# A change to a kernel

A Trainium2 kernel in raw Bass. Each change is traced through the code before it is run; then its result is given, and at the end why.

## The inputs

From the reference program:

~~~python
D_MODEL = 1024
BATCH = 1
SEQ = 256
DEPTH = 1
N_HEADS = 8
QK_NOPE_DIM = 64
QK_ROPE_DIM = 32
V_HEAD_DIM = 64
Q_LORA_RANK = 256
KV_LORA_RANK = 256
ROPE_THETA = 10000.0
ATTN_WIDTH = N_HEADS * V_HEAD_DIM
Q_BLOCK = 128
FOURIER_GROUPS = 8
FOURIER_GROUP_DIM = 64
FOURIER_WIDTH = FOURIER_GROUPS * FOURIER_GROUP_DIM
N_BRANCHES = 2
N_EXPERT_GROUPS = 4
EXPERTS_PER_GROUP = 8
N_EXPERTS = N_EXPERT_GROUPS * EXPERTS_PER_GROUP
TOP_K_INNER = 2
D_EXPERT = 256
N_ADA = 6
EPS = 1e-6
IN_SIZES = (Q_LORA_RANK, KV_LORA_RANK, QK_ROPE_DIM, FOURIER_WIDTH, N_BRANCHES * D_MODEL)
IN_SPLITS = tuple(int(v) for v in np.cumsum(IN_SIZES)[:-1])
IN_COLS = int(sum(IN_SIZES))
DEPTH_2 = 2
GRID_W = 64
CTX_LEN = 256
HEAD_DIM = 64
NA_HEADS = D_MODEL // 2 // HEAD_DIM
NA_WIN_ROWS = 8
NA_WIN_COLS = 16
DIFF_HEAD_DIM = 64
DIFF_V_DIM = 2 * DIFF_HEAD_DIM
DIFF_HEADS = D_MODEL // 2 // DIFF_V_DIM
NA_WIDTH = NA_HEADS * HEAD_DIM
DIFF_QK_WIDTH = DIFF_HEADS * 2 * DIFF_HEAD_DIM
N_MOD = 9
def setup_inputs(seed=0):
    out = dict(first_inputs(seed))
    for name, value in second_inputs(seed + 1).items():
        if name != "x":
            out[name + "_2"] = value
    return out
def setup_inputs(seed=0):
    import zlib
    import numpy as np
    out = dict(_drawn_inputs(seed))
    spreads = {}
    factors = {'g_norm_mix': 8.0,
     'g_q_lat': 8.0,
     'g_kv_lat': 8.0,
     'b_gates': 8.0,
     'g_norm_ffn': 2.821,
     'b_router_group': 6.133,
     'b_router_expert': 8.0,
     'na_rpb_2': 6.134}
    for name, (base, spread) in spreads.items():
        noise = np.random.default_rng([zlib.crc32(name.encode()), seed]).standard_normal(out[name].shape)
        drawn = base * np.exp(spread * noise) if base else spread * noise
        out[name] = __import__('jax').numpy.asarray(drawn.astype(out[name].dtype))
    for name, factor in factors.items():
        out[name] = (out[name] * factor).astype(out[name].dtype)
    return out
~~~

## The kernel

This version passes the check below. Parts that the changes do not touch are left out, as marked.

~~~python
import concourse.bass as bass
from concourse import mybir
from contextlib import ExitStack
import numpy as np
P = 128
D = 1024
KD = D // P
S = 256
TB = S // P
EPS = 1e-6
H1, NOPE, ROPE, VD = 8, 64, 32, 64
QKD = NOPE + ROPE
# ... lines 13 to 71 left out
def build(nc, pages, mpages, acts, vecs, mbias, small):
# ... lines 73 to 75 left out
    with ctx:
        def sb(name, shape, dt=f32):
            return ctx.enter_context(nc.sbuf_tensor(name, shape, dt))
# ... lines 79 to 88 left out
        HT = sb("HT", [P, KD, S])
# ... lines 90 to 103 left out
        ONES = sb("ONES", [P, P])
# ... lines 105 to 216 left out
        PS = [ctx.enter_context(nc.psum_tensor(f"bank{b}", [P, 512], f32)) for b in range(8)]
        ACC, GU, MODB, MISC = (0, 1, 2, 3), (4, 5), 6, 7
# ... lines 219 to 225 left out
        s_tile = sem("tile_done")
        s_fa = sem("act_read_tile")
# ... lines 228 to 312 left out
        tile("ss1", 1, (MISC,), "act")
# ... lines 314 to 323 left out
        tile("ss6", 1, (MISC,), "act")
# ... lines 325 to 350 left out
        for a in range(DF_N + 3):
# ... lines 352 to 359 left out
            if a >= 3 and (a - 3) % 2 == 1:
                tile(f"od{(a - 3) // 2}", 1, (MISC,), "dve")
        tile("sssub", 2, (0, 1), None, own=None, free=lambda i: (sem("sub_norm"), i + 1))
        tile("aout", 4, (2, 3, 4, 5), "dve", PA["aout"])
        tile("ss7", 1, (MISC,), "act")
        sums("acc_01", PA["ff01"] + FF_UNITS * UNIT_PAGES - 1)
        tile("ss8", 1, (MISC,), "act")
        sums("acc_10", PA["ff10"] + FF_UNITS * UNIT_PAGES - 1)
        tile("ss9", 1, (MISC,), "act")
# ... lines 369 to 373 left out
        tile("ss10", 1, (MISC,), "act")
        sums("acc_11", PA["ff11"] + FF_UNITS * UNIT_PAGES - 1)
        tile("ss11", 1, (MISC,), "act")
        prev_free, last = {}, {}
        for key in order:
            b, _, rel = tiles[key]
            prev_free[key] = last.get(b)
            last[b] = rel
        def bank(name, i=0):
            return PS[tiles[name, i][0]]
# ... lines 384 to 391 left out
        NORMS = [
            (HT, "y", "g_mix", 0, ADA + 8, ADA, 0),
            (HT, "x", "g_ffn", 0, ADA + 32, ADA + 24, 0),
            (CT, "yc", "norm_g", 0, MOD0 + 8, MOD0, 1),
            (HT, "h", "g_fin1", 0, FIN + 8, FIN, 0),
            (HT, "y", "norm_g", 0, MOD0 + 8, MOD0, 0),
            (CT, "yc", "norm_g", 8, MOD0 + 32, MOD0 + 24, 1),
            (HT, "y", "norm_g", 8, MOD0 + 32, MOD0 + 24, 0),
            (HT, "y", "norm_g", 16, MOD0 + 56, MOD0 + 48, 0),
            (HT, "y", "norm_g", 24, MOD1 + 8, MOD1, 0),
            (HT, "y", "norm_g", 32, MOD1 + 32, MOD1 + 24, 0),
            (HT, "y", "norm_g", 40, MOD1 + 56, MOD1 + 48, 0),
            (HT, None, "g_fin2", 0, None, None, 0),
# ... lines 405 to 408 left out
        TAIL = {"ff01": 8, "ff10": 9, "ff11": 11}
# ... lines 410 to 441 left out
        def _(sp):
# ... lines 443 to 525 left out
        def _(pool):
# ... lines 527 to 537 left out
            link(p_.tensor_copy(AK[:, 0, :], POSI))
            link(p_.tensor_scalar(ANG[:, 0, :], AK[:, 0, :], INVF[:, 0:1], None, ALU.mult))
            link(p_.tensor_copy(ANG[:, 1, :], ANG[:, 0, :]))
            MAGIC = 1.5 * 2.0 ** 23
            link(p_.tensor_scalar(AK[:, 0, :], ANG[:, 0, :], 1.0 / (2.0 * np.pi), 0.25, ALU.mult, ALU.add))
            link(p_.tensor_scalar(AK[:, 1, :], ANG[:, 1, :], 1.0 / (2.0 * np.pi), None, ALU.mult))
            link(p_.tensor_scalar(AK, AK, MAGIC, None, ALU.add))
            link(p_.tensor_scalar(AK, AK, MAGIC, None, ALU.subtract))
            two_pi = 2.0 * np.pi
            parts = []
            left = two_pi
            for scale in (2.0 ** 5, 2.0 ** 13, 2.0 ** 21):
                part = np.round(left * scale) / scale
                parts.append(float(part))
                left -= part
            parts.append(float(np.float32(left)))
            for part in parts:
                link(p_.tensor_scalar(CSA, AK, -part, None, ALU.mult))
                link(p_.tensor_tensor(ANG, ANG, CSA, ALU.add))
            link(p_.tensor_scalar(ANG[:, 0, :], ANG[:, 0, :], float(np.pi / 2), None, ALU.add))
            PI = float(np.nextafter(np.float32(np.pi), np.float32(0)))
            p_.tensor_scalar(ANG, ANG, PI, -PI, ALU.min, ALU.max).then_inc(sem("ang"), 1)
            def ring(p0, n):
                with pool.Fori(0, n // SLOTS) as i:
                    for q in range(SLOTS):
                        rest(p0 + q, i)
                for p in range(p0 + n // SLOTS * SLOTS, p0 + n):
                    rest(p)
            ring(0, PA["ctx_ff"])
            p_.iota(IOTA, [[1, P]], base=0, channel_multiplier=0, allow_small_or_imprecise_dtypes=True)
            p_.iota(PIDX, [[0, 1]], base=0, channel_multiplier=1, allow_small_or_imprecise_dtypes=True)\
                .then_inc(sem("iota"), 1)
            for u in range(2, NUNIT):
                for part in range(2):
                    if (u, part) not in BY_POOL:
                        continue
                    pool.wait_ge(s_mhi, 2 * u + part + 1)
                    if u < NUNIT - 1:
                        p_.tensor_tensor(PAIRL[u % 2][:, part].rearrange("p k n -> p (k n)"), expert_raw(u, part),
                                         PAIRH[u % 2][:, part, :].bitcast(f32), ALU.subtract).then_inc(s_mlo, 1)
                        continue
                    for h, low in enumerate(low_parts(u, part)):
                        half = slice(h * PAGE // 2, (h + 1) * PAGE // 2)
                        last = p_.tensor_tensor(low.rearrange("p k n -> p (k n)"), expert_raw(u, part)[:, half],
                                                PAIRH[u % 2][:, part, half].bitcast(f32), ALU.subtract)
                    last.then_inc(s_mlo, 1)
            pool.wait_ge(s_gu, NUNIT)
            ring(PA["ctx_ff"], RPAGES - PA["ctx_ff"])
        @block.tensor
        def _(pe):
            mm = nc.tensor.matmul
            def mm3(out, w, x, start, stop):
                mm(out, w[0], x[0], start=start, stop=False, skip_group_check=True)
                mm(out, w[0], x[1], start=False, stop=False, skip_group_check=True)
                return mm(out, w[1], x[0], start=False, stop=stop, skip_group_check=True)
            def mm3x(out, x, w, start, stop):
                mm(out, x[0], w[0], start=start, stop=False, skip_group_check=True)
                mm(out, x[1], w[0], start=False, stop=False, skip_group_check=True)
                return mm(out, x[0], w[1], start=False, stop=stop, skip_group_check=True)
            def arrived(p, i=0):
                pe.wait_ge(s_lo, i * 2 * UNIT_PAGES + (p + 1))
                return WH[:, p % SLOTS, :], WL[:, p % SLOTS, :]
            def shaped(pair, pattern, **sizes):
                return [x.rearrange(pattern, **sizes) for x in pair]
            def mod_product(m, i=0, nv=1):
                pe.wait_ge(s_macc, i * 2 + (m + 1))
                if m:
                    pe.wait_ge(s_modev, i * 2 + m)
                for b in range(2):
                    for vi in range(nv):
                        last = mm(PS[MODB][:, S + 2 * b + vi:S + 2 * b + vi + 1], MACC[:, m % 2, vi, b * P:(b + 1) * P],
                                  ONES[:, 0:1], start=True, stop=True, skip_group_check=True)
                last.then_inc(s_modp, 1)
            def norm_chunk(n, c):
                ps = opened(pe, f"ss{n}") if c == 0 else bank(f"ss{n}")
                pe.wait_ge(s_sq, NCH * n + c + 1)
                for k in (2 * c, 2 * c + 1):
                    last = mm(ps[:, 0:S], ONES[:], XR[:, k, :], start=(k == 0), stop=(k == KD - 1), skip_group_check=True)
                if c == NCH - 1:
                    last.then_inc(s_tile, 1)
# ... lines 618 to 623 stand in the diff
                return tile_page(ps, x, w, lambda k: pe.wait_ge(s_yf, KD * n + k + 1), lambda k: y_ready(n, k))
            def tile_page(ps, x, w, high, low):
                for k in range(KD):
                    high(k)
                    for h in range(2):
                        o = ps[:, h * S:(h + 1) * S]
                        mm(o, w(0, k, h), x[0][:, k, :], start=(k == 0 and h == 0), stop=False, skip_group_check=True)
                        mm(o, w(1, k, h), x[0][:, k, :], start=False, stop=False, skip_group_check=True)
                    low(k)
                    for h in range(2):
                        last = mm(ps[:, h * S:(h + 1) * S], w(0, k, h), x[1][:, k, :], start=False, stop=(k == KD - 1),
                                  skip_group_check=True)
                return last
            def linear(p, ps, x, ready=None, k_tiles=KD, wcol=FU, off=0, inc=True):
                w = shaped([a[:, 0:k_tiles * wcol] for a in arrived(p)], "p (k n) -> p k n", k=k_tiles)
                for b in range(2):
                    c = off + b * P
                    for k in range(k_tiles):
                        if ready is not None and b == 0:
                            ready(k)
                        last = mm3(ps[:, b * S:(b + 1) * S], [a[:, k, c:c + P] for a in w], [a[:, k, :] for a in x],
                                   k == 0, k == k_tiles - 1)
                if inc:
                    last.then_inc(s_page, 1)
                return last
            Y, YC = (YH, YL), (YCH, YCL)
            def ff_pass(name, norm_of, between=()):
                p0, u0, n, src, acc, parts = PASSES[name]
                x = OPERANDS[src]
                tail = TAIL[name] if name in TAIL else None
                before(acc)
                for b in GU:
                    rel = last_read[b]
                    if rel is not None:
                        pe.wait_ge(*rel)
                def unit(u, i, vectors):
                    p, U = p0 + UNIT_PAGES * u, u0 + u
                    for j in range(2):
                        w = shaped(arrived(p + j, i), "p (k g n) -> p k g n", k=KD, g=2)
                        pe.wait_ge(s_hid, i * 4 + (2 * U + j + 1))
                        if u == 0 and j == 0:
                            first_page(norm_of, PS[GU[j]], x, lambda a, k, g: w[a][:, k, g, :]).then_inc(s_page, 1)
                            if name == "ctx_ff":
                                last_scatter()
                            continue
                        for g in range(2):
                            for k in range(KD):
                                last = mm3(PS[GU[j]][:, g * S:(g + 1) * S], [a[:, k, g, :] for a in w],
                                           [a[:, k, :] for a in x], k == 0, k == KD - 1)
                        last.then_inc(s_page, 1)
                    if vectors:
                        for at_unit, ss in MID_NORM[name]:
                            if u >= at_unit:
                                pe.wait_ge(*tiles[ss, 0][2])
                        mod_product(MOD_AT[name] + u - 1, i, len(vectors[1]))
                    w = shaped(arrived(p + 2, i), "p (j n) -> p j n", j=2)
                    def down(b, j):
                        if u == 0 and j == 0 and b % 2 == 0:
                            opened(pe, acc, b // 2)
                        return mm3(PS[ACC[b // 2]][:, (b % 2) * S:(b % 2 + 1) * S],
                                   [a[:, j, b * P:(b + 1) * P] for a in w], (HH[:, j, :], HL[:, j, :]),
                                   u == 0 and j == 0 and b % 2 == 0, True)
                    for j in range(2):
                        pe.wait_ge(s_hid, i * 4 + (2 * U + j + 3))
                        for b in range(KD):
                            last = down(b, j)
                            if u == n - 1 and j == 1 and b % 2 and b < KD - 1:
                                last.then_inc(s_tile, 1)
# ... lines 692 to 697 stand in the diff
                last_read.clear()
                for b in range(8):
                    last_read[b] = None
                for key in order:
                    if key[0] == name:
                        break
                    last_read[tiles[key][0]] = tiles[key][2]
            pe.wait_ge(sem("ones"), 1)
            def row_sum(j):
                pe.wait_ge(sem(f"first_in_{BY_PE[j]}"), 16)
                for k in range(KD):
                    last = mm(PS[1 + j][0:1, 0:FU], CA[:, k, 0:1], FIRST[BY_PE[j]][:, k, :], start=(k == 0), stop=(k == KD - 1))
                last.then_inc(sem("row_summed"), 1)
            def row_turn(j):
                pe.wait_ge(sem("row_copied") if j < 3 else sem("last_row_copied"), j + 1 if j < 3 else 1)
                for b in range(2):
                    c = S + 2 * BY_PE[j] + b
                    last = mm(PS[MODB][:, c:c + 1], ROWS[j][:, b * P:(b + 1) * P], ONES[0:1, 0:1], start=True, stop=True,
                              skip_group_check=True)
                return last
            def column_sum(j):
                pe.wait_ge(sem("first_summed"), j + 1)
                for b in range(2):
                    c = S + 2 * BY_DVE[j] + b
                    mm(PS[MODB][:, c:c + 1], MACC[:, j // 2, j % 2, b * P:(b + 1) * P], ONES[:, 0:1], start=True, stop=True,
                       skip_group_check=True)
            pe.wait_ge(sem("silu_c"), 1)
            row_sum(0)
            row_sum(1)
            norm(0)
            row_sum(2)
            column_sum(0)
            column_sum(1)
            row_turn(0)
            row_turn(1)
            row_sum(3)
            column_sum(2)
            row_turn(2)
            column_sum(3)
            row_turn(3).then_inc(s_modp, len(FIRST))
            w = shaped(arrived(PA["win_q"]), "p (k n) -> p k n", k=KD)
            first_page(0, opened(pe, "q"), Y, lambda a, k, h: w[a][:, k, h * P:(h + 1) * P]).then_inc(s_page, 1)
            linear(PA["win_kv"], opened(pe, "kv"), Y)
            mod_product(8)
            pe.wait_ge(sem("in_small"), 16 * N_SMALL)
            pe.wait_ge(s_xs, KD)
            ps = opened(pe, "kr")
            for k in range(KD):
                last = mm(ps[NOPE:QKD, 0:S], WKR[:, k, :], XS[:, k, :], start=(k == 0), stop=(k == KD - 1))
            last.then_inc(s_tile, 1)
            ps = opened(pe, "sslat")
            pe.wait_ge(sem("lat_sq"), 2)
            for t in range(2):
                for k in range(KL):
                    last = mm(ps[:, t * S:(t + 1) * S], ONES[:], XR[:, t * KL + k, :], start=(k == 0), stop=(k == KL - 1))
            last.then_inc(s_tile, 1)
            mod_product(9)
            linear(PA["win_f"], opened(pe, "f", 0), Y)
            linear(PA["win_f"] + 1, opened(pe, "f", 1), Y)
            ps = opened(pe, "rotk")
            pe.wait_ge(sem("kr_sin"), 1)
            mm(ps[NOPE:QKD, 0:S], ROTA[NOPE:QKD, NOPE:QKD], KS[NOPE:QKD, :], start=True, stop=True).then_inc(s_tile, 1)
            def gate(q):
                linear(G_AT[q], opened(pe, f"g{q}"), Y)
            def up_query(t):
                w = shaped([a[:, 0:KL * H1 * QKD] for a in arrived(UP_AT["uq"])], "p (k h n) -> p k h n", k=KL, h=H1)
                ps = opened(pe, f"qh{t}")
                for hh in range(2):
                    for k in range(KL):
                        last = mm3(ps[0:QKD, hh * S:(hh + 1) * S], [a[:, k, 2 * t + hh, :] for a in w],
                                   [a[:, k, :] for a in YC], k == 0, k == KL - 1)
                last.then_inc(s_tile if t < 3 else s_page, 1)
            def up_key(t):
                w = shaped([a[:, 0:KL * H1 * NOPE] for a in arrived(UP_AT["uk"])], "p (k h n) -> p k h n", k=KL, h=H1 // 2)
                ps = opened(pe, f"kh{t}")
                for hh in range(2):
                    for k in range(KL):
                        last = mm3(ps[:, hh * S:(hh + 1) * S], [a[:, k, 2 * t + hh, :] for a in w],
                                   [a[:, KL + k, :] for a in YC], k == 0, k == KL - 1)
                last.then_inc(s_tile if t < 1 else s_page, 1)
# ... lines 778 to 821 left out
            def pv1(h):
# ... lines 823 to 827 left out
                for kb in range(TB):
                    last = mm(ps[o:o + VD, 0:S], V1[:, kb, h * VD:(h + 1) * VD], PT1[:, h % 2, kb, :],
                              start=(kb == 0), stop=(kb == TB - 1), skip_group_check=True)
# ... lines 831 to 888 left out
            def logits():
                ps = opened(pe, "rt")
                for k in range(KD):
                    pe.wait_ge(s_yf, KD + k + 1)
                    last = mm(ps[0:NG + NEXP, 0:S], WRT[:, k, :], XS[:, k, :], start=(k == 0), stop=(k == KD - 1),
                              skip_group_check=True)
# ... lines 895 to 901 left out
            def turn_tokens(a):
                t, n = a // 2, a % 2
                for k in range(4):
                    last = nc.tensor.transpose(PS[1 + a][:, k * P:(k + 1) * P], XS[:, 4 * n + k, t * P:(t + 1) * P], IDENT[:])
                last.then_inc(sem("tokens_turned"), 1)
            def ranks():
                pe.wait_ge(sem("rt_gd"), 1)
                pe.wait_ge(sem("triangle"), 1)
                ps = PS[SPARE]
                mm(ps[:, 0:2 * NG], TRI, OH.rearrange("p t g -> p (t g)"), start=True, stop=False, skip_group_check=True)
                mm(ps[:, NG:2 * NG], ONES[:], OH[:, 0, :], start=False, stop=True, skip_group_check=True)
                mm(ps[:, 2 * NG:3 * NG], ONES[:], OH[:, 0, :], start=True, stop=False, skip_group_check=True)
                mm(ps[:, 2 * NG:3 * NG], ONES[:], OH[:, 1, :], start=False, stop=True, skip_group_check=True)\
                    .then_inc(sem("ranked"), 1)
            def gather(j, r):
                ps = PS[GATE_UP[1]] if j == 0 and r == 1 else PS[SPARE]
# ... lines 918 to 923 left out
                for k in range(4):
                    for t in range(TB):
                        last = mm(ps[:, k * P:(k + 1) * P], YT[:, t, (4 * r + k) * P:(4 * r + k + 1) * P], EM[:, t, :],
                                  start=(t == 0), stop=(t == TB - 1), skip_group_check=True)
                last.then_inc(s_gat, 1)
            def aux(j):
                ps = PS[TURN if j == 0 else SPARE]
# ... lines 931 to 936 left out
                for t in range(TB):
                    last = mm(ps[:, S:S + NE8], EM[:, t, :], CW8[:, t, :], start=(t == 0), stop=(t == TB - 1),
                              skip_group_check=True)
                last.then_inc(s_aux, 1)
            def to_tokens(ps, j, r):
                for b in range(2):
                    k = 2 * r + b
                    mm(ps[:, b * S:(b + 1) * S], OSH[:, k * P:(k + 1) * P], ET[:, j % 2, :], start=True, stop=False,
                       skip_group_check=True)
                    last = mm(ps[:, b * S:(b + 1) * S], OSL[:, k * P:(k + 1) * P], ET[:, j % 2, :], start=False, stop=True,
                              skip_group_check=True)
                return last
            def scatter(j, r):
# ... lines 950 to 954 left out
                to_tokens(PS[SPARE], j, r).then_inc(s_sct, 1)
# ... lines 956 to 960 left out
            def gate_up(u, ks):
                ps, x = PS[GATE_UP[u % 2]], (XGH[u // NE8 % 2], XGL[u // NE8 % 2])
# ... lines 963 to 972 left out
                for k in ks:
# ... lines 974 to 976 left out
                    else:
                        mm(out, xh, hi[:, k, :, :], start=(k == 0), stop=False, skip_group_check=True)
                        mm(out, xl, hi[:, k, :, :], start=False, stop=False, skip_group_check=True)
                        for part in range(2):
                            last = mm(out[:, part, :], xh, low_of(u, part, k), start=False, stop=(k == KD - 1),
                                      skip_group_check=True)
                if KD - 1 in ks:
                    last.then_inc(s_gu, 1)
            def early_gate_up(u, part):
                ps, x = PS[GATE_UP[u % 2]], (XGH[0], XGL[0])
# ... lines 987 to 1003 left out
            def turn_hid(u):
# ... lines 1005 to 1008 left out
                for j in range(2):
                    last = nc.tensor.transpose(PS[TURN][:, j * P:(j + 1) * P], HID[:, j, :], IDENT[:])
                last.then_inc(s_gturn, 1)
            def down(u):
# ... lines 1013 to 1017 left out
                for j in range(2):
                    for n in range(2):
                        last = mm(PS[OUT[n]][:, :], HTT[:, j, :], w[:, j * D + n * 512:j * D + n * 512 + 512],
                                  start=(u % NE8 == 0 and j == 0), stop=(u % NE8 == NE8 - 1 and j == 1), skip_group_check=True)
# ... lines 1022 to 1094 left out
            for a in range(NA_N + 3):
# ... lines 1096 to 1107 left out
                if a >= 3:
                    b = a - 3
                    h, qb = b // TB, b % TB
                    if qb == 1:
# ... lines 1112 to 1118 left out
                        for kt in range(NKT):
                            last = mm(ps[o:o + HD, 0:S], VA[:, kt, h * HD:(h + 1) * HD], PT2[:, h % 2, kt, :],
                                      start=(kt == 0), stop=(kt == NKT - 1), skip_group_check=True)
# ... lines 1122 to 1131 left out
                if c == 0:
                    last.then_inc(s_tile, 1)
            pe.wait_ge(sem("in_mid"), 16 * N_MID)
            for q in range(2):
                linear(PA["proj_b"] + q, opened(pe, f"qb{q}"), Y)
            turned2(0)
            key2(0, 0)
            turned2(1)
            key2(0, 1)
            key2(1, 0)
            turned2(2)
            key2(1, 1)
            turned2(3)
            mod_product(MOD_AT["mixer"] + 2)
            value(PA["proj_b"] + 4, opened(pe, "vb0", 0), Y, None)
            value(PA["proj_b"] + 4, opened(pe, "vb0", 1), YC, s_page)
            value(PA["proj_b"] + 5, opened(pe, "vb1x"), Y, s_tile)
            mod_product(MOD_AT["mixer"] + 3)
            def subnorm_sum(t):
                ps = opened(pe, "sssub", t)
                pe.wait_ge(sem("sub_sq"), t + 1)
                for c in range(4):
                    last = mm(ps[:, c:c + 1], XR[:, 2 * t + c // TB, c % TB * P:(c % TB + 1) * P], ONES[:, 0:1],
                              start=True, stop=True, skip_group_check=True)
                last.then_inc(s_tile, 1)
            for a in range(DF_N + 3):
                if a < DF_N:
                    h, qb = a // TB, a % TB
                    if a == 0:
                        pe.wait_ge(sem("rope2"), 1)
                        pe.wait_ge(s_fa, tiles["kbc1", 0][2][1])
                    for mp in range(2):
                        o = HD * mp
                        ps = opened(pe, f"sd{2 * a + mp}")
                        mm(ps[:, :], QA[o:o + HD, h, qb * P:(qb + 1) * P], KA[o:o + HD, h, :],
                           start=True, stop=True).then_inc(s_tile, 1)
                if a == 1:
                    value(PA["proj_b"] + 5, opened(pe, "vb1c"), YC, s_page)
                if 2 <= a < DF_N + 2:
                    turn2(f"ptd{a - 2}", "pn3", a - 2, PROBD[(a - 2) % 3][:, 0, :])
                if a >= 3:
                    b = a - 3
                    h, qb = b // TB, b % TB
                    if qb == 1:
                        if h == 0:
                            pe.wait_ge(s_fd, tiles["vb1c", 0][2][1])
                        ps = opened(pe, f"od{h}")
                        pe.wait_ge(sem("pt3"), b + 1)
                        for kt in range(NKT):
                            last = mm(ps[:, 0:S], VA[:, kt, h * P:(h + 1) * P], PT2[:, h % 2, kt, :],
                                      start=(kt == 0), stop=(kt == NKT - 1))
                        last.then_inc(s_tile, 1)
                if a == DF_N + 2:
                    subnorm_sum(0)
            def subnorm_spread(t):
                pe.wait_ge(sem("sub_diagonal"), t + 1)
                mm(bank("sssub", t)[:, :], ONES[:], RT[:], start=True, stop=True, skip_group_check=True)\
                    .then_inc(sem("sub_spread"), 1)
            def out_half(q, half):
                w = shaped(arrived(PA["aout"] + q), "p (k n) -> p k n", k=KD)
                ps = opened(pe, "aout", q) if half == 0 else bank("aout", q)
                for b in range(2):
                    for k in range(4 * half, 4 * half + 4):
                        if half and q == 0 and b == 0:
                            pe.wait_ge(sem("sub_norm"), (k - 4) // 2 + 1)
                        last = mm3(ps[:, b * S:(b + 1) * S], [a[:, k, b * P:(b + 1) * P] for a in w],
                                   [a[:, k, :] for a in Y], k == 0 and b == 0, k == KD - 1)
                if half:
                    last.then_inc(s_page, 1)
            pe.wait_ge(sem("na_split"), 1)
            out_half(0, 0)
            subnorm_spread(0)
            subnorm_sum(1)
            out_half(1, 0)
            subnorm_spread(1)
            out_half(2, 0)
            for q in range(4):
                if q == 3:
                    out_half(3, 0)
                out_half(q, 1)
# ... lines 1212 to 1217 stand in the diff
                ps = opened(pe, f"cg{q}")
                if q == 0:
                    w = shaped(arrived(PA["cin"]), "p (k n) -> p k n", k=KD)
                    first_page(9, ps, Y, lambda a, k, h: w[a][:, k, h * P:(h + 1) * P]).then_inc(s_page, 1)
                else:
                    linear(PA["cin"] + 2 * q, ps, Y)
                linear(PA["cin"] + 2 * q + 1, opened(pe, f"ch{q}"), Y)
                mod_product(MOD_AT["cin"] - 1 + q)
            for q in range(4):
                linear(PA["cin"] + 8 + q, opened(pe, "cb", q), Y)
                if 1 <= q < 3:
                    mod_product(MOD_AT["cin"] + 2 + q)
            for q in range(4):
                ps = opened(pe, "cout", q)
                if q == 0:
                    w = shaped(arrived(PA["cout"]), "p (k n) -> p k n", k=KD)
                    tile_page(ps, YC, lambda a, k, h: w[a][:, k, h * P:(h + 1) * P],
                              lambda k: pe.wait_ge(sem("bv_done"), k // 2 + 1), lambda k: None).then_inc(s_page, 1)
                else:
                    linear(PA["cout"] + q, ps, YC)
# ... lines 1238 to 1243 stand in the diff
            f = nc.scalar.activation
            chain = [0]
            def link(ins):
                chain[0] += 1
                ins.then_inc(s_ac, 1)
                act.wait_ge(s_ac, chain[0])
            def free(ins, name, i=0):
                assert tiles[name, i][2][0] is s_fa or tiles[name, i][2][0] == s_fa
                ins.then_inc(s_fa, 1)
            def norm(n, source=None, page=None):
                norm_squares(n, source, page)
                norm_result(n)
            def norm_squares(n, source=None, page=None):
                src = NORMS[n][0]
                if n:
                    act.wait_ge(s_yf, KD * n)
                    act.wait_ge(s_y, KD * SPLITS[n])
                for c in range(NCH):
                    if source is not None:
                        act.wait_ge(s_fd, tiles[source, c][2][1])
                    f(XR[:, 2 * c:2 * c + 2, :], src[:, 2 * c:2 * c + 2, :], ACT.Square).then_inc(s_sq, 1)
                    if page is not None and c < NCH - 1:
                        after(page + c)
            def norm_result(n):
                norm_root(n)
                norm_scaled(n)
            def norm_root(n):
                ps = filled(act, f"ss{n}")
                free(f(RT[:, 0:S], ps[:, 0:S], ACT.Sqrt, bias=EPSC[:, 0:1], scale=1.0 / D), f"ss{n}")
            def norm_scaled(n, ks=range(KD)):
                src, dst, _, _, sc, sh, vi = NORMS[n]
                if sh is None:
                    return
                out = HT if dst == "h" else XS if dst == "x" else OPERANDS[dst][0]
                for k in ks:
                    act.wait_ge(s_xr, KD * n + k + 1)
                    f(out[:, k, :], XR[:, k, :], ACT.Identity, bias=MODT[:, sh + k, vi:vi + 1]).then_inc(s_yf, 1)
                    if n in PLAIN:
                        f(XS[:, k, :], XR[:, k, :], ACT.Identity, bias=MODT[:, sh + k, vi:vi + 1]).then_inc(s_xs, 1)
            def split(p, i=0):
                if p >= SLOTS:
                    act.wait_ge(s_page, i * 2 * UNIT_PAGES + (p + 1 - SLOTS))
                act.wait_ge(slot[p % SLOTS], i * (2 * UNIT_PAGES // SLOTS * 16) + 16 * (p // SLOTS + 1))
                f(WH[:, p % SLOTS, :], raw[:, p % SLOTS, :], ACT.Copy).then_inc(s_hi, 1)
            at, cap = [0], [PA["ctx_ff"] - 1]
            def after(p):
                while at[0] <= min(p + SLOTS, cap[0]):
                    split(at[0])
                    at[0] += 1
            def ff_pass(name, between=()):
                p0, u0, n, src, acc, parts = PASSES[name]
                assert at[0] == p0 + SLOTS
                def unit(u, i, vectors):
                    p = p0 + UNIT_PAGES * u
                    for j in range(2):
                        act.wait_ge(s_page, i * 2 * UNIT_PAGES + (p + j + 1))
                        f(SIL[:, j, :], PS[GU[j]][:, 0:S], ACT.Silu).then_inc(s_silu, 1)
                        if p + j + SLOTS < RPAGES:
                            split(p + j + SLOTS, i)
                    if p + 2 + SLOTS < RPAGES and not (u == n - 1 and name in TAIL):
                        split(p + 2 + SLOTS, i)
                units(act, parts, unit, between)
                at[0] = p0 + UNIT_PAGES * n + SLOTS - (1 if name in TAIL else 0)
            def routing_exp():
                act.wait_ge(sem("rt_gd"), 1)
                link(f(RW[:, 1, 0:8], RW[:, 1, 0:8], ACT.Exp))
                act.wait_ge(sem("rt_d2"), 1)
                f(RW[:, 1, 8:10], RW[:, 1, 8:10], ACT.Exp).then_inc(sem("rt_exp"), 1)
            def soft_exp(out, ps, bias, total):
                return f(out, ps, ACT.Exp, bias=bias, accum_out=total)
            for dst, src, s_in in ((V[:], vecs, "in_vecs"), (POSI, small["pos"].partition_broadcast(QKD), "in_pos"),
                                   (INVF[:], small["invf"], "in_pos"), (HT[:], acts[0], "in_x"), (MB[:], mbias, "in_mb")):
                act.dma_start(dst, src).then_inc(sem(s_in), 16)
            act.wait_ge(sem("in_vecs"), 16)
            f(CA[:].rearrange("p k v -> p v k"), V[:, VCOL["c"]:VCOL["c"] + 24].rearrange("p (v k) -> p v k", v=3),
              ACT.Silu).then_inc(sem("silu_c"), 1)
            act.wait_ge(sem("eps"), 1)
            act.wait_ge(sem("in_x"), 16)
            norm_squares(0)
            def row_copy(j):
                act.wait_ge(sem("row_summed"), j + 1)
                f(ROWS[j], PS[1 + j][0:1, 0:FU], ACT.Copy).then_inc(sem("row_copied"), 1)
# ... lines 1326 to 1388 left out
            def gathered_hi(j, r):
                act.wait_ge(s_gat, 2 * j + r + 1)
                ps = PS[3] if j == 0 and r == 1 else PS[5]
                f(XGH[j % 2][:, 4 * r:4 * r + 4, :], ps[:, :].rearrange("p (k n) -> p k n", k=4), ACT.Copy).then_inc(s_xh, 1)
            def hid_copy(u):
# ... lines 1394 to 1396 left out
                f(HTT, PS[4][:, 0:2 * P].rearrange("p (j n) -> p j n", j=2), ACT.Copy).then_inc(s_ght, 1)
            def out_copy(j):
# ... lines 1399 to 1401 left out
                for n in range(2):
                    f(OSH[:, n * 512:(n + 1) * 512], PS[n][:, :], ACT.Copy).then_inc(s_os, 1)
            for a in range(4):
                act.wait_ge(sem("tokens_turned"), a + 1)
                f(YT[:, a // 2, (a % 2) * 512:(a % 2) * 512 + 512], PS[1 + a][:, :], ACT.Copy).then_inc(sem("tokens_copied"), 1)
# ... lines 1407 to 1420 left out
            for u in range(NUNIT):
# ... lines 1422 to 1426 left out
                f(SIL[:, u % 2, :].rearrange("p (j n) -> p j n", j=2),
                  PS[2 + u % 2][:, :].rearrange("p (j g n) -> p j g n", j=2, g=2)[:, :, 0, :], ACT.Silu).then_inc(s_gsil, 1)
# ... lines 1429 to 1549 left out
        def _(dve):
# ... lines 1551 to 1563 left out
            def mod_sum(m, vectors, i=0):
# ... lines 1565 to 1568 left out
                for k in range(KD):
                    if k:
                        dve.wait_ge(s_mx, i * 2 * (KD - 1) + ((KD - 1) * m + k))
                    for slot_v, vi in enumerate(vectors):
                        part, c = PS[MISC][:, slot_v * FU:(slot_v + 1) * FU], CA[:, k, vi:vi + 1]
# ... lines 1574 to 1580 left out
            def mod_take(m, i=0, nv=1):
# ... lines 1582 to 1584 left out
                v.tensor_tensor(cols(MODT), PS[MODB][:, S:S + 4].rearrange("p (b v) -> p b v", v=2)[:, :, 0:nv], cols(MB),
# ... lines 1586 to 1640 left out
            def ff_pass(name, between=()):
# ... lines 1642 to 1644 left out
                def unit(u, i, vectors):
                    U = u0 + u
                    for j in range(2):
# ... lines 1648 to 1653 left out
                        sil, hid = SIL[:, j, :], PS[GU[j]][:, S:2 * S]
# ... lines 1655 to 1668 left out
            v.memset(ONES[:], 1.0).then_inc(sem("ones"), 1)
# ... lines 1670 to 1672 left out
            for j, m in enumerate(BY_DVE):
# ... lines 1674 to 1676 left out
                part = PS[MISC][:, 0:FU]
# ... lines 1678 to 1694 left out
            v.tensor_copy(ROWS[3], PS[4][0:1, 0:FU]).then_inc(sem("last_row_copied"), 1)
            dve.wait_ge(sem("in_mb"), 16)
            dve.wait_ge(s_modp, len(FIRST))
            v.tensor_tensor(MODT[:, 0:16, 0], PS[MODB][:, S:S + 16], MB[:, 0:16, 0], ALU.add).then_inc(s_modev, len(FIRST))
# ... lines 1699 to 1828 left out
            residual("wout", (HT, modcol(ADA + 16)))
# ... lines 1830 to 1872 left out
            rk = PS[5][:, 0:TB * NG].rearrange("p (t g) -> p t g", t=TB)
            cnt, big7 = PS[5][:, TB * NG:TB * NG + NG], lambda a, n: RW[:, 7, a:a + n]
# ... lines 1875 to 1928 left out
            def gathered_lo(j, r):
                dve.wait_ge(s_xh, 2 * j + r + 1)
                ps = PS[3] if j == 0 and r == 1 else PS[5]
# ... lines 1932 to 1934 left out
            def aux_copy(j):
                dve.wait_ge(s_aux, j + 1)
                ps = PS[4 if j == 0 else 5]
                v.tensor_copy(ET[:, j % 2, :], ps[:, 0:S]).then_inc(s_auxd, 1)
                v.tensor_copy(CWS[:, j, :], ps[:, S:S + NE8]).then_inc(s_auxd, 1)
            def add_tokens(j, r):
                dve.wait_ge(s_sct, 4 * j + r + 1)
                for b in range(2):
                    k = 2 * r + b
                    last = v.scalar_tensor_tensor(out=HT[:, k, :], in0=PS[5][:, b * S:(b + 1) * S],
                                                  scalar=MODT[:, ADA + 40 + k, 0:1], in1=HT[:, k, :], op0=ALU.mult, op1=ALU.add)
                last.then_inc(s_scd, 1)
            def out_low(j):
                if j:
                    dve.wait_ge(s_sct, 4 * j)
                for n in range(2):
                    half = slice(n * 512, (n + 1) * 512)
                    dve.wait_ge(s_os, 2 * j + n + 1)
                    v.tensor_tensor(OSL[:, half], PS[n][:, :], OSH[:, half].bitcast(f32), ALU.subtract).then_inc(s_osl, 1)
# ... lines 1954 to 1974 left out
            for u in range(NUNIT):
# ... lines 1976 to 1981 left out
                v.scalar_tensor_tensor(out=HID, in0=SIL[:, u % 2, :].rearrange("p (j n) -> p j n", j=2), scalar=CWS[:, j, e:e + 1],
                                       in1=PS[2 + u % 2][:, :].rearrange("p (j g n) -> p j g n", j=2, g=2)[:, :, 1, :],
# ... lines 1984 to 2015 left out
            residual("acc_moe", (HT, modcol(ADA + 40)))
# ... lines 2017 to 2019 left out
            residual("acc_00", (HT, half_gate(MOD0 + 16, 0)))
# ... lines 2021 to 2126 left out
            residual("aout", (HT, modcol(MOD0 + 40)))
# ... lines 2128 to 2130 left out
            residual("acc_01", (HT, half_gate(MOD0 + 64, 0)))
# ... lines 2132 to 2134 left out
            residual("acc_10", (HT, half_gate(MOD1 + 16, 0)))
# ... lines 2136 to 2139 left out
            TAPS = PS[MISC][:, S:2 * S]
# ... lines 2141 to 2167 left out
            residual("cout", (HT, modcol(MOD1 + 40)))
            norm(10)
            ff_pass("ff11")
            residual("acc_11", (HT, half_gate(MOD1 + 64, 0)))
# ... lines 2172 to 2287 left out
~~~

## The check

Each version is built for the chip and then run in the instruction-level simulator with its race detector on. The run must end, and the outputs must be finite and agree with the reference within bounds. A version can fail by a data race, a semaphore race, a deadlock, NaN or inf, wrong values, a read of memory that it has not written, or a refusal by the build. The simulator fills memory that was never written with NaN and refuses most reads of bytes that still belong to an earlier tile.

## Change 1, to the kernel above

~~~diff
--- before.py
+++ after.py
@@ -618,6 +618,9 @@
             def norm(n):
                 for c in range(NCH):
                     norm_chunk(n, c)
+            def stay_awake(n):
+                for _ in range(8):
+                    mm(PS[0 if n == 7 else GU[1]][:, S:2 * S], ONES[:], HT[:, 0, :], start=True, stop=True, skip_group_check=True)
             def y_ready(n, k=KD - 1):
                 pe.wait_ge(s_y, KD * SPLITS[n] + k + 1)
             def first_page(n, ps, x, w):
@@ -692,6 +695,8 @@
                     last.then_inc(s_page, 1)
                     if u == n - 1 and tail is not None:
                         norm(tail)
+                        if tail < 11:
+                            stay_awake(tail)
                 units(pe, parts, unit, between)
             last_read = {}
             def before(name):
@@ -1212,6 +1217,7 @@
                 if q:
                     norm_chunk(7, q - 1)
             norm_chunk(7, NCH - 1)
+            stay_awake(7)
             ff_pass("ff01", 7)
             ff_pass("ff10", 8)
             for q in range(4):
@@ -1238,6 +1244,7 @@
                 if q:
                     norm_chunk(10, q - 1)
             norm_chunk(10, NCH - 1)
+            stay_awake(10)
             ff_pass("ff11", 10)
         @block.scalar
         def _(act):
~~~

### Trace

1. Hunks.
- Hunk 1 defines `stay_awake(n)`: eight matmuls, stationary `ONES[:]`, moving `HT[:, 0, :]`, output columns 256:512 of bank 0 (n == 7) or bank 5 (`GU[1]`), each `start=True, stop=True`, with no wait and no increment.
- Hunk 2 calls it after `norm(tail)` in a pass's last unit when `tail < 11`; from `TAIL`, that is ff01 (8) and ff10 (9).
- Hunk 3 calls `stay_awake(7)` between `norm_chunk(7, NCH - 1)` and ff01.
- Hunk 4 calls `stay_awake(10)` before ff11.

2. Operands. `ONES` is [128,128] and `HT` is [128,8,256], both made by `sb` with default f32. K is 128, M is 128, N is 256: 1 KiB per partition, half a bank. Both operands are in SBUF and the output is in PSUM, which the Trainium skill (PSUM page) requires. `ONES` was awaited by `pe.wait_ge(sem("ones"), 1)`. Legal.

3. Who writes `HT[:, 0, :]` before the read? The DVE `residual` calls do: aout (n=7), acc_01 (8), acc_10 (9), cout (10). `NORMS` rows 7 to 10 all have `HT` as source. ACT squares `src[:, 0:2, :]` for c=0, and PE waits `s_sq` at `NCH * n + c + 1` in `norm_chunk`. With NCH=4 (two tiles per chunk, KD=8), n=7 ends with a wait for 32. ACT itself is ordered after DVE by `act.wait_ge(s_fd, tiles[source, c][2][1])` where a source is given; the square needs that same tile. The chain DVE, ACT, PE covers HT tile 0 at all four calls.

4. Does any later writer of HT overtake these reads? The norm destinations in rows 7 to 10 are "y", not "h". The next HT writes are the residuals of acc_01, acc_10, cout and acc_11, each of a PE result issued after the new matmuls. The Trainium skill's TensorE page says matmuls start and complete in program order, so the increment a residual needs follows the read. ACT squaring HT at that time is only a read. Closed.

5. n=7, bank 0. `aout` is on banks 2 to 5, so the last tile in bank 0 is `sssub` 0, released by (`sub_norm`, 1). `subnorm_spread(0)` writes all 512 columns of it. In `out_half(0, 1)` PE waits `(k - 4) // 2 + 1` = 1, 1, 2, 2, so `sub_norm` >= 2 is met before `stay_awake(7)`. No reader remains. Afterwards acc_01 takes its banks: `down(0, 0)` has start True and clears the bank's bits; b=1 writes 256:512 with start False onto cleared bits and overwrites. The dummy sums do not leak in.

6. n=8 and n=9, bank 5. Can DVE still be reading `PS[GU[1]][:, S:2 * S]`, or ACT `[:, 0:S]`? Before `down` with j=1 PE waits `s_hid` >= 4i + 2U + 4. A next unit would write bank 5 after waiting 2(U+1) + 1 + 1 = 2U + 4, the same count, so it is the release threshold. ACT's Silu read feeds the DVE product through `SIL`, so it is covered. Both waits precede `norm(tail)`. Columns 256:512 get finite sums over partitions of HT.

7. What follows in bank 5? In ff10 unit 0, j=1 starts each half with `k == 0` True, so both halves are overwritten. g=0 is complete before g=1 clears the bits. After n=9 come the cin tiles, whose bank list is left out; `linear` starts each half at k=0 and `first_page` starts at k=0, h=0, then overwrites on clear bits. Either way stale dummy data is replaced.

8. n=10, bank 5. The banks of cg, ch, cb and cout are left out. If cout uses bank 5, its DVE read is finished: the squares of norm 10 depend on the residual, and PE waited for the fourth chunk. If the convolution's tiles use it, `bv_done` up to 4 was awaited before the first cout product, and those tiles feed that result. No live reader shows. ff11 then starts bank 5 afresh.

9. Flags and liveness. `start=True` clears bits across the whole bank, so an open group in bank 0 or 5 would be lost; none is open at the four points: aout is finished, and the `down` groups sit in banks 0 to 3 while the dummies go to bank 5. No semaphore count moves and no wait is added, so no cycle can arise. The output is never read.

10. Weighing: no fault found. The riskiest access is the unguarded write to bank 5 at the end of ff01 and ff10; `pe.wait_ge(s_hid, i * 4 + (2 * U + j + 3))` with j=1 closes it. The remaining doubt is the unseen cin and cout bank list. The forecast is a pass.

Verdict before the run: it passes the check (chance of passing: 88 in 100).

### Result

The version passed the check. It also gave the right result on a Trainium2 chip.

## Why change 1 passed

A near version failed with a data race:

~~~text
PsumBankConflict: PSUM bank conflict (core 0): Activation READ(bank7) and the earlier PE WRITE(bank7) both use PSUM bank 7, partitions 0-31, and nothing orders them: the earlier instruction is PE instruction #7419 and engine Activation is only synchronized with PE instructions through #7411.
Prior Instruction I-9616 :  PE Matmult out=[dt.float32@bank7_set+256:[[512, 128], [1, 256]]] in=[dt.float32@HT_set:[[2048, 128], [1, 256]], dt.float32@ONES_set:[[128, 128], [1, 128]]] start_tensor_calc=True stop_tensor_calc=True tile_size=(128, 128) tile_position=(0, 0) 
[cut]
~~~

From that version to this one:

~~~diff
--- before.py
+++ after.py
@@ -621,5 +621,5 @@
             def stay_awake(n):
                 for _ in range(8):
-                    mm(PS[MISC][:, S:2 * S], ONES[:], HT[:, 0, :], start=True, stop=True, skip_group_check=True)
+                    mm(PS[0 if n == 7 else GU[1]][:, S:2 * S], ONES[:], HT[:, 0, :], start=True, stop=True, skip_group_check=True)
             def y_ready(n, k=KD - 1):
                 pe.wait_ge(s_y, KD * SPLITS[n] + k + 1)
~~~

The change could most easily break on the bank that receives the dummy products. The near version wrote `PS[MISC][:, S:2 * S]`, which is bank 7. The `ss` tiles for norms 7 to 10 also use `(MISC,)`. `norm_chunk` ends with `last.then_inc(s_tile, 1)`, after which ACT may run the Sqrt on `ps[:, 0:S]` while PE issues eight more matmuls with no wait.

The message fits. The PE write is at `bank7_set+256`, and Activation is synchronized only through PE #7411. The write #7419 is eight matmuls later, one per trip of `range(8)`. The read is not printed; it is likely the `norm_root` Sqrt.

Columns 0:256 and 256:512 are disjoint, but the Trainium skill's PSUM page says two engines on one bank and quadrant collide even so. That page and the message decide the case.

`PS[0 if n == 7 else GU[1]]` moves the write to bank 0 or 5. Bank 0's last reader is awaited through `sub_norm`, and bank 5's, at n = 8 and 9, through `s_hid` in `down`'s loop before `norm(tail)`. For n = 10 the bank lists of the cin and cout tiles are left out; the passing run shows no conflict there.

The trace in hindsight. Steps 5 and 6 decided it: they closed bank 0 by `sub_norm` and bank 5 by `s_hid`.

Step 8 is false where it says "`bv_done` up to 4 was awaited before the first cout product". The wait is `k // 2 + 1` inside `tile_page`, so 4 is reached at k=6, after the products of k=0 to 5. It still precedes `stay_awake(10)`, so its conclusion stands.

Steps 6 and 8 rested on left-out lines: the `s_hid` increments, the cin and cout bank lists, and ACT's call of norm 10. The result settles the bank doubt for the simulator, and the right output was also seen on the chip. Bank 7, where ACT reads the sums just made, was never weighed.

To carry over. When filler matmuls are added after a product that has just signalled a reader, check that their PSUM bank, not only their columns, has no reader on another engine still unordered with PE.
